# A change to a kernel

A Trainium2 kernel in raw Bass. Each change is traced through the code before it is run; then its result is given, and at the end why.

## The inputs

From the reference program:

~~~python
D_MODEL = 2048
BATCH = 1
SEQ = 512
DEPTH = 1
CHUNK = 64
Q_BLOCK = 128
N_MIXERS = 3
N_HEADS = 4
HEAD_DIM = 256
ATTN_WIDTH = N_HEADS * HEAD_DIM
DIFF_QK_DIM = HEAD_DIM // 2
D_FF = -(-8 * D_MODEL // (3 * 256)) * 256
RMS_EPS = 1e-6
DIFF_EPS = 1e-5
ALIBI_MAX_EXP = 8.0
HI = lax.Precision.HIGHEST
kernel_name = "chunk_causal_hybrid_fox_stickbreak_diffattn"
_drawn_inputs = setup_inputs
def setup_inputs(seed: int = 0) -> dict:
    key = jax.random.key(seed)
    keys = jax.random.split(key, 20)
    D, H, A = D_MODEL, N_HEADS, ATTN_WIDTH
    n_fox = len(range(0, DEPTH, N_MIXERS))
    n_sb = len(range(1, DEPTH, N_MIXERS))
    n_diff = len(range(2, DEPTH, N_MIXERS))
    def nrm(i, shape, scale):
        return jax.random.normal(keys[i], shape, jnp.float32) * scale
    return {
        "x": nrm(0, (BATCH, SEQ, D), 1.0),
        "norm_mix": 1.0 + nrm(1, (DEPTH, D), 0.02),
        "fox_w_in": nrm(2, (n_fox, D, 3 * A + H), D ** -0.5),
        "fox_b_f": 2.0 + nrm(3, (n_fox, H), 0.5),
        "fox_w_out": nrm(4, (n_fox, A, D), A ** -0.5),
        "sb_w_in": nrm(5, (n_sb, D, 3 * A), D ** -0.5),
        "sb_w_out": nrm(6, (n_sb, A, D), A ** -0.5),
        "diff_w_in": nrm(7, (n_diff, D, 3 * A), D ** -0.5),
        "diff_lambda_q1": nrm(8, (n_diff, DIFF_QK_DIM), 0.1),
        "diff_lambda_k1": nrm(9, (n_diff, DIFF_QK_DIM), 0.1),
        "diff_lambda_q2": nrm(10, (n_diff, DIFF_QK_DIM), 0.1),
        "diff_lambda_k2": nrm(11, (n_diff, DIFF_QK_DIM), 0.1),
        "diff_subln": 1.0 + nrm(12, (n_diff, HEAD_DIM), 0.02),
        "diff_w_out": nrm(13, (n_diff, A, D), A ** -0.5),
        "norm_ffn": 1.0 + nrm(14, (DEPTH, D), 0.02),
        "ffn_w_gate_up": nrm(15, (DEPTH, D, 2 * D_FF), D ** -0.5),
        "ffn_w_down": nrm(16, (DEPTH, D_FF, D), D_FF ** -0.5),
        "final_norm": 1.0 + nrm(17, (D,), 0.02),
    }
def setup_inputs(seed=0):
    import zlib
    import numpy as np
    out = dict(_drawn_inputs(seed))
    spreads = {}
    factors = {'norm_mix': 4.331, 'norm_ffn': 4.0, 'final_norm': 2.822}
    for name, (base, spread) in spreads.items():
        noise = np.random.default_rng([zlib.crc32(name.encode()), seed]).standard_normal(out[name].shape)
        drawn = base * np.exp(spread * noise) if base else spread * noise
        out[name] = __import__('jax').numpy.asarray(drawn.astype(out[name].dtype))
    for name, factor in factors.items():
        out[name] = (out[name] * factor).astype(out[name].dtype)
    return out
~~~

## The kernel

This version passes the check below. Parts that the changes do not touch are left out, as marked.

~~~python
from contextlib import ExitStack
import concourse.bass as bass
from concourse import mybir
F32 = mybir.dt.float32
F32R = mybir.dt.float32r
ALU = mybir.AluOpType
ACT = mybir.ActivationFunctionType
AX = mybir.AxisListType.X
P = 128
SLAB = 2048
RAW = 3
RING = 2
# ... lines 13 to 18 left out
class At:
    def __init__(self, off, per=0, i=0):
        assert per % (RAW * RING) == 0
        self.off, self.per, self.i = off, per, i
        self.raw, self.ring = off % RAW, off % RING
    def count(self, more=0):
        return self.per * self.i + (self.off + more)
    def landed(self):
        return (16 * (self.per // RAW)) * self.i + 16 * (self.off // RAW + 1)
    def plus(self, j):
        return At(self.off + j, self.per, self.i)
HALF = 256
QK8 = 8
# ... lines 32 to 38 stand in the diff
class Unit:
    def __init__(self, r, u):
        self.r, self.u = r, u
        self.nth = u - PLAIN if r is None else u
        self.first = 8 + 7 * self.nth if r is None else 7 * u
    def part(self, e):
        return counted(G0_PARTS, G_PARTS, self.r, self.first + e + 1)
    def product(self, e):
        return counted(G0_PARTS, G_PARTS, self.r, self.first + e + 1)
    def sums(self, j):
        return counted(2, 8, self.r, 2 * self.nth + j)
    def added_by_dma(self):
        return 16 if self.r is None else 64 * self.r + 16 * (1 + self.nth + 1)
    def combined(self, j):
        return counted(6, 24, self.r, 6 * self.nth + j)
    def copied(self, j):
        return counted(2, 8, self.r, 2 * self.nth + j)
    def taken(self, j):
        return counted(3, 12, self.r, 3 * self.nth + j)
    def silu_before(self):
        return counted(4, 4, self.r, self.u)
    def acts(self):
        return counted(4, 4, self.r, self.u)
    def next(self):
        return Unit(self.r, self.u + 1)
class Down:
    def __init__(self, r, j):
# ... lines 66 to 72 stand in the diff
        return Down(self.r, self.j + 1)
    def count(self, e):
# ... lines 75 to 80 stand in the diff
        return counted(7, 7, self.r, e)
    def batch(self):
        return 16 if self.r is None else 16 * self.r + 32
LOADS_0 = {("plain", 0): (2, 1), ("plain", 1): (3, 1), ("plain", 2): (4, 1), ("plain", 3): (5, 1),
           ("plain", 4): (0, 1), ("plain", 5): (1, 1), ("plain", 6): (4, 2), ("plain", 7): (5, 2),
           ("B11", 3): (2, 2), ("B12", 3): (3, 2), ("B22", 3): (4, 3), ("B21", 3): (5, 3)}
SLOT_LOADS_0 = (1, 1, 2, 2, 3, 3)
SLOT_LOADS = (2, 2, 2, 2, 4, 4)
SLOTS = {"B11": (0, 2), "B12": (1, 3), "B22": (4, 4), "B21": (5, 5)}
def fox_layer(nc, x, norm_mix, w_in, b_f, w_out, norm_ffn, w_gu, w_down, norm_out, out):
    _, S, D = x.shape
# ... lines 92 to 94 left out
    F = w_down.shape[1]
# ... lines 96 to 100 left out
    G = 4
    GROUPS = F // P // G
    FFN = 3 * G
    SCALE = HD ** -0.5
    FIRST_WO = PER_HEAD * H
    FIRST_FFN = FIRST_WO + 2 * NC
    SLABS = FIRST_FFN + FFN * GROUPS
    TRI = NT * (NT + 1) // 2 * P
    assert S == BANK and ND * P == SLAB and NC == NT == G == 4 and NH == 2 and GROUPS * G * P == F
    assert FIRST_FFN % RING == 0 and SCALE == 2.0 ** -4
# ... lines 111 to 123 left out
    with ExitStack() as ctx:
        def sb(name, shape, dt=F32):
            return ctx.enter_context(nc.sbuf_tensor(name, shape, dt))
        def sem(name):
            return ctx.enter_context(nc.semaphore(name))
# ... lines 129 to 136 left out
        gain_out = placed("gain_out", 56, [P, D])
        scratch = placed("scratch", 104, [P, NT, BANK])
        pack = [placed(f"pack{i}", kb, [P, 1, 8 * HALF]) for i, kb in enumerate((16, 48))]
        down_slot = [placed(f"down_slot{i}", kb, [P, PAIRS, BANK]) for i, kb in enumerate((0, 120, 184, 192, 128, 8))]
        OPERAND_AT = (32, 136, 144, 96, 112, 40, 24)
        operand = [[placed(f"operand{e}_{n}", kb + 4 * part, [P, PAIRS, HALF], F32R) for part, n in enumerate(("hi", "lo"))]
                   for e, kb in enumerate(OPERAND_AT)]
        operand_raw = [placed(f"operand{e}_raw", kb + 4, [P, PAIRS, HALF]) for e, kb in enumerate(OPERAND_AT)]
# ... lines 145 to 191 left out
        pairs = sb("pairs", [P, 2])
# ... lines 193 to 214 left out
        PART_OF = ("B11", "B11", "B11", "B21", "B12", "B22", "B11")
        UNIT_BANKS = ((0, 1, 2, 3), (4, 7, 5, 6))
        def bank_of(at, which):
            return UNIT_BANKS[0 if at.r is None else (at.u + 1) % 2][which]
# ... lines 219 to 225 left out
        def ring(r, part, n):
            at = (n + G0_PARTS) % 2 if r is None else n % 2
            return split[part][:, 0, at * PART:(at + 1) * PART]
        def parts(r, more):
            return counted(G0_PARTS, G_PARTS, r, more)
        def place(r, name, i):
            if (name, i) in LOADS_0 and r is None:
                return LOADS_0[name, i]
            n = SLOTS[name][i % 2]
            before = i - G if r is None else i
            return n, (SLOT_LOADS_0[n] if r is None else 0) + (before // 2 if n < 4 else before) + 1
        def wait_loaded(eng, r, name, i):
            n, nth_load = place(r, name, i)
            eng.wait_ge(part_in[n], 16 * nth_load if r is None else (16 * SLOT_LOADS[n]) * r
                        + 16 * (SLOT_LOADS_0[n] + nth_load))
        EIGHTHS = (0, 3, 4, 5, 2, 6, 7)
# ... lines 242 to 248 stand in the diff
            return down_slot[down_place(dn, name)][:, 0:dn.pairs, :].rearrange("p q n -> p (q n)")
        def wait_down_loaded(eng, dn, name):
            n = down_place(dn, name)
# ... lines 252 to 257 left out
        def down_banks(dn, which):
            first = BANK_PAIRS[(2 * dn.j + which) % 4]
            return ps[:, first:first + 2, :]
        DOWN_SEVEN = ((0, 0, 0, 1), (1, 1, 1, 1), (0, 0, 1, -1), (1, 0, 1, 1), (0, 1, 1, -1), (2, 0, 0, 1), (0, 1, 0, 1))
        def y_pair(dn, e):
            _, half, second, _ = DOWN_SEVEN[e]
            cb = dn.j + 2 * second
            return xres[:, 2 * half:2 * half + 2, cb * BANK:(cb + 1) * BANK]
        def is_last(r):
            return isinstance(r, int) and r == GROUPS - 2
        LAST_UNIT = Unit(GROUPS - 2, G - 1)
        x_in = [sem(f"x_in{i}") for i in range(NT)]
        gain_in = sem("gain_in")
# ... lines 271 to 319 left out
        t_lo = sem("t_lo")
        highs_read = sem("highs_read")
        product = sem("product")
# ... lines 323 to 330 left out
        a_done = sem("a_done")
# ... lines 332 to 345 left out
        d_sum = sem("d_sum")
        d_hi = sem("d_hi")
        d_lo = sem("d_lo")
# ... lines 349 to 354 stand in the diff
        def pad(part):
            return oT[0][:, part * 4:(part + 1) * 4, :].rearrange("p a b -> p (a b)").rearrange(
                "p (k n) -> p k n", n=P)
# ... lines 358 to 380 left out
        def wait_used(eng, at):
# ... lines 382 to 384 left out
            elif n < FIRST_FFN:
                cb, second = divmod(n - FIRST_WO, 2)
                if second:
# ... lines 388 to 395 left out
        def _(sp):
            def load(at, view, source, first=False):
                if not first:
                    sp.wait_ge(lo_ready, at.count(1 - RAW))
# ... lines 400 to 402 left out
            def load_head(h):
                at = At(0, PER_HEAD, h)
                for j in range(PER_HEAD):
                    a = at.plus(j)
                    col = h * HD + ((j // NH) * A + (j % NH) * P)
                    load(a, tile_of(a, P), w_in_v[:, :, bass.ds(col, P)],
                         first=isinstance(h, int) and j < RAW)
            for tb in range(NT):
                sp.dma_start(xres[:, tb, :], x_v[:, tb, :]).then_inc(x_in[tb], 16)
                if tb == 0:
                    sp.dma_start(gain[:], norm_mix.rearrange("a d -> (a d)").partition_broadcast(P)
                                 ).then_inc(gain_in, 16)
# ... lines 415 to 417 left out
            sp.dma_start(bf_all[:], b_f.rearrange("a h -> (a h)").partition_broadcast(P)).then_inc(bf_in, 16)
            load_head(0)
            with sp.Fori(1, H) as h:
# ... lines 421 to 427 left out
            def load_part(r, name, i):
                n, _ = place(r, name, i)
                if name == "plain":
                    up, second, u = i % 4 >= 2, i % 2, 1 + i // 4
                else:
                    up, second, u = name in ("B12", "B22"), name in ("B21", "B22"), i
                col = u * P + up * F if r is None else (G * P) * r + (G * P + u * P + up * F)
                sp.dma_start(slot(n).rearrange("p (k n) -> p k n", n=P),
                             w_gu_v[:, QK8 * second:QK8 * second + QK8, bass.ds(col, P)]).then_inc(part_in[n], 16)
# ... lines 437 to 439 left out
            def load_after(at):
                more = G - at.u - 1 if is_last(at.r) else 2
                if more > 1:
                    sp.wait_ge(t_lo, at.part(4))
                    load_part(at.r, "B12", at.u + 2)
                if at.r is None:
                    store_pack(0, 0, 4)
                elif at.u == 0:
                    store_pack(2 * at.r + 1, 1, 8 * at.r + 8)
                elif at.u == 2:
                    store_pack(2 * at.r + 2, 0, 8 * at.r + 12)
                if more:
                    sp.wait_ge(t_lo, at.part(5))
                    load_part(at.r, "B22", at.u + 1)
                    sp.wait_ge(t_lo, at.part(6))
                    load_part(at.r, "B21", at.u + 1)
                if more > 1:
                    load_part(at.r, "B11", at.u + 2)
            def load_down(dn, name):
                second = name in ("B21", "B22")
                cb = dn.j + (2 if name in ("B12", "B22") else 0)
                n = down_place(dn, name)
                sp.dma_start(down_slot[n][:, 0:dn.pairs, :],
                             w_down_v[:, bass.ds(dn.first_pair, dn.pairs), int(second), cb * BANK:(cb + 1) * BANK]
                             ).then_inc(down_in[n], 16)
            def load_operand(dn, e):
                sp.dma_start(operand_raw[e][:, 0:dn.pairs, :],
                             a_load[:, bass.ds(dn.first_pair, dn.pairs), EIGHTHS[e], :]).then_inc(operand_in[e], 16)
            def load_after_down(dn):
                last = isinstance(dn.r, int) and dn.r == LAST_BATCH
                more = 1 - dn.j if last else 2
                then = dn.next()
                def operands(*es):
                    if dn.j == 1 and more:
                        for e in es:
                            sp.wait_ge(d_product, dn.count(e) + 1)
                            load_operand(then, e)
                operands(0, 1, 2)
                if more:
                    sp.wait_ge(d_lo, dn.count(4) + 1)
                    load_down(then, "B22")
                if more > 1:
                    load_down(then.next(), "B12")
                operands(3, 4)
                if more:
                    sp.wait_ge(d_lo, dn.count(6) + 1)
                    load_down(then, "B21")
                if more > 1:
                    load_down(then.next(), "B11")
                operands(5, 6)
# ... lines 490 to 493 left out
            for n, name, i in ((1, "B11", 3), (2, "B12", 3), (3, "plain", 6), (4, "plain", 7), (6, "B12", 4),
                               (7, "B22", 3), (8, "B21", 3)):
                sp.wait_ge(t_lo, n)
# ... lines 497 to 500 left out
            sp.wait_ge(t_lo, at.part(4))
            load_part(None, "B12", 5)
            store_pack(0, 0, 4)
            sp.wait_ge(t_lo, at.part(5))
            load_part(None, "B22", 4)
            sp.wait_ge(t_lo, at.part(6))
            load_part(None, "B21", 4)
            load_part(None, "B11", 5)
            with sp.Fori(0, GROUPS - 2) as r:
                for u in range(G):
                    load_after(Unit(r, u))
            for u in range(G):
                load_after(Unit(GROUPS - 2, u))
            at, first, second = LAST_UNIT, Down(None, 0), Down(None, 1)
            for which in range(2):
                sp.wait_ge(stored[which], 16 * (GROUPS - which))
            sp.wait_ge(product, at.product(0))
            load_down(first, "B11")
            load_operand(first, 0)
            sp.wait_ge(product, at.product(1))
            load_down(first, "B12")
            load_operand(first, 1)
            sp.wait_ge(product, at.product(2))
# ... lines 524 to 548 stand in the diff
                    sp.dma_start(out_v[:, tb, q * BANK:(q + 1) * BANK], y(tb, q)).then_inc(out_done, 16)
            sp.wait_ge(out_done, 16 * NT * NC)
        @block.gpsimd
        def _(pool):
# ... lines 553 to 572 left out
            for norm in range(2):
                for tb in range(NT):
# ... lines 575 to 578 left out
                    else:
                        pool.wait_ge(sq_done, NT + NT * NC * norm - NT + tb + 1)
                        step(nc.gpsimd.tensor_tensor(out=pairs[:], in0=sumsq[:, tb, 0:2], in1=sumsq[:, tb, 2:4],
                                                     op=ALU.add))
                        step(nc.gpsimd.tensor_tensor(out=v1, in0=pairs[:, 0:1], in1=pairs[:, 1:2], op=ALU.add))
# ... lines 584 to 587 left out
                    if tb == 0:
                        pool.wait_ge(gain_in, 16 * (norm + 1))
# ... lines 590 to 594 left out
            def part_by_dma(at, j, into, other, done):
                if at.r is not None or j:
                    pool.wait_ge(part_turns, counted(2, 8, at.r, 2 * at.nth + j))
# ... lines 598 to 600 left out
            def unit_sums(at):
                pool.wait_ge(t_sum, at.sums(1))
                wait_loaded(pool, at.r, "B22", at.u)
                part_by_dma(at, 0, "B12", "B22", added3)
                pool.wait_ge(t_lo, at.part(2))
                wait_loaded(pool, at.r, "B21", at.u)
                part_by_dma(at, 1, "B11", "B21", added4)
            unit_sums(Unit(None, PLAIN))
            with pool.Fori(0, GROUPS - 2) as r:
                for u in range(G):
                    unit_sums(Unit(r, u))
            for u in range(G):
                unit_sums(Unit(GROUPS - 2, u))
            pool.wait_ge(part_turns, 2 * (GROUPS * G - PLAIN))
            def add_by_dma(dn, i):
                if dn.r is not None or dn.j or i:
                    pool.wait_ge(turns, counted(4, 4, dn.r, 2 * dn.j + i))
                into, other = (("B12", "B22"), ("B11", "B21"))[i]
                if i:
                    pool.wait_ge(d_lo, dn.count(2) + 1)
                else:
                    pool.wait_ge(d_sum, dn.sums(1))
                wait_down_loaded(pool, dn, other)
                nc.gpsimd.tensor_tensor(out=turn_of[:], in0=half[:], in1=half[:], op=ALU.add).then_inc(turns, 1)
                pool.dma_start(down_part(dn, into), down_part(dn, other), accum_op=ALU.add
                               ).then_inc((d_added3, d_added4)[i], 16)
# ... lines 627 to 636 stand in the diff
                    pool.wait_ge(sq_done, squared(q, tile))
                    block_of = y(2 * half_of + tile, cb)
                    nc.gpsimd.tensor_tensor(out=block_of, in0=block_of, in1=gain_out[:, cb * BANK:(cb + 1) * BANK],
                                            op=ALU.mult).then_inc(weighted, 1)
# ... lines 641 to 645 left out
            last = Down(LAST_BATCH, 0)
            add_by_dma(last, 0)
            add_by_dma(last, 1)
            pool.wait_ge(gain_in, 16 * 3)
# ... lines 650 to 652 left out
            add_by_dma(last.next(), 0)
            weigh(3)
            add_by_dma(last.next(), 1)
# ... lines 656 to 669 left out
        def _(act):
            def split_hi(at, first=False):
# ... lines 672 to 674 left out
                nc.scalar.activation(split[0][:, at.ring, :], raw[:, at.raw, :], ACT.Copy).then_inc(hi_ready, 1)
            def take_hT(norm, tb, chunks=range(NC)):
                for q in chunks:
                    act.wait_ge(h_turned, 4 * NT * norm + 4 * tb + q + 1)
                    nc.scalar.activation(turned_to(0, norm, tb, q),
                                         ps[:, turned(norm, tb, q)[0], :].rearrange("p (c t) -> p c t", t=P),
                                         ACT.Copy).then_inc(hT_hi, 1)
            def scale(norm, tb):
                act.wait_ge(rstd_ready, NT * norm + tb + 1)
                for q in range(OWN[norm], NC):
                    if tb:
                        act.wait_ge(h_turned, 4 * NT * norm + 4 * tb + q - 3)
                    nc.scalar.activation(tmp[:, q, :], y(tb, q), ACT.Copy,
# ... lines 688 to 694 left out
            def take_v(h):
                for b in range(2):
                    act.wait_ge(vt_done, 2 * h + (b + 1))
                    nc.scalar.activation(v[0][:, 2 * b:2 * b + 2, :],
                                         ps[:, PVB[b], :].rearrange("p (t d) -> p t d", d=HD),
                                         ACT.Copy).then_inc(v_hi, 1)
            def take_pT(h):
                for b in range(PT_BANKS):
                    act.wait_ge(pt_done, PT_BANKS * h + (b + 1))
                    nc.scalar.activation(pT[0][:, b * BANK:b * BANK + pt_cols[b]], ps[:, SC[b], 0:pt_cols[b]],
                                         ACT.Copy).then_inc(pt_hi, 1)
            def take_o(h):
                for d in range(NH):
                    act.wait_ge(pv_done, NH * h + (d + 1))
                    nc.scalar.activation(oT[0][:, h * NH + d, :], ps[:, PVB[d], :], ACT.Copy).then_inc(o_hi, 1)
            def take_qk(h, at, j):
                wait_used(act, at.plus(j))
                nc.scalar.activation(qk[j // NH][0][:, j % NH, :], ps[:, PROJ[j % 2], :], ACT.Copy,
                                     scale=SCALE if j < NH else 1.0).then_inc(qk_hi, 1)
            def head(at, h, before=None):
                fresh = before is None
                if not fresh:
# ... lines 717 to 720 left out
                if not fresh:
# ... lines 722 to 724 left out
                if not fresh:
# ... lines 726 to 732 left out
                for j in range(VV):
                    wait_used(act, at.plus(QK + j))
                    nc.scalar.activation(vT[:, j, :], ps[:, PROJ[j % 2], :], ACT.Copy).then_inc(v_taken, 1)
# ... lines 736 to 751 left out
            for r in range(4):
                nc.scalar.activation(pad(0)[:, :, r::32], wf[:], ACT.Copy).then_inc(pad_hi, 1)
# ... lines 754 to 783 left out
            act.dma_start(gain[:], norm_ffn.rearrange("a d -> (a d)").partition_broadcast(P)).then_inc(gain_in, 16)
            def square(count, cb, tb, scratch):
                act.wait_ge(added, count)
# ... lines 787 to 808 left out
            def finish(tb):
                act.wait_ge(rstd_ready, NT * 2 + tb + 1)
                for cb, q in ((2, 0), (3, 4)):
                    act.wait_ge(weighted, (8 if q else 0) + tb + 1)
                    nc.scalar.activation(y(tb, cb), y(tb, cb), ACT.Copy,
                                         scale=rstd[:, tb:tb + 1]).then_inc(out_act, 1)
            def part_hi(r, n, source):
                if r is None and n < 2:
                    wait_used(act, At(FIRST_FFN))
                else:
                    act.wait_ge(highs_read, parts(r, n - 1))
                    act.wait_ge(t_lo, parts(r, n - 1))
                nc.scalar.activation(ring(r, 0, n), source, ACT.Copy).then_inc(t_hi, 1)
# ... lines 822 to 824 left out
            def sum_hi(at, e):
                if e == 4:
                    act.wait_ge(added3, at.added_by_dma())
                elif e == 6:
                    act.wait_ge(added4, at.added_by_dma())
                else:
                    act.wait_ge(t_sum, at.sums(e))
                part_hi(at.r, at.first + e, slot(place(at.r, PART_OF[e], at.u)[0]))
            def copy_first(at):
                act.wait_ge(product, at.product(0))
                if at.r is None:
                    act.wait_ge(a_done, PLAIN)
                else:
                    act.wait_ge(combined, at.combined(-5))
                nc.scalar.activation(ps[:, bank_of(at, 3), :], ps[:, bank_of(at, 0), :],
                                     ACT.Copy).then_inc(q_copied, 1)
            def copy_second(at):
                act.wait_ge(product, at.product(1))
                if at.r is not None:
                    act.wait_ge(combined, at.combined(-2))
                nc.scalar.activation(qq[:], ps[:, bank_of(at, 1), :], ACT.Copy).then_inc(q_copied, 1)
            def take_left(out, bank):
                nc.scalar.activation(out, ps[:, bank, 0:HALF], ACT.Copy).then_inc(x_taken, 1)
            def take_gate_before(at):
                act.wait_ge(product, at.product(-1))
# ... lines 850 to 853 left out
            def copy_plain(f, source):
                act.wait_ge(a_done, f + 1)
                nc.scalar.activation(pack[f // 2][:, 0, (0, 6 * HALF, 0)[f]:(0, 6 * HALF, 0)[f] + S], source,
                                     ACT.Copy).then_inc(a_copied, 1)
            def unit(at):
                end = is_last(at.r) and at.u == G - 1
                if at.r is not None:
# ... lines 861 to 863 left out
                if at.r is not None:
# ... lines 865 to 868 left out
                plain_hi(at.r, at.first + 3, "B21", at.u)
# ... lines 870 to 872 left out
                act.wait_ge(product, at.product(3))
                act.wait_ge(a_done, at.acts())
# ... lines 875 to 878 left out
                act.wait_ge(product, at.product(5))
                take_left(cc[:, 0:HALF], bank_of(at, 2))
                if end:
                    down_hi(Down(None, 0), 0)
                    split_operand(Down(None, 0), 0)
                else:
                    sum_hi(at.next(), 1)
            def down_hi(dn, e):
                if e in (1, 2):
                    act.wait_ge(d_sum, dn.sums(e))
                elif e == 4:
                    act.wait_ge(d_added3, dn.added_by_dma())
                elif e == 6:
# ... lines 892 to 894 left out
                if dn.r is None and dn.j == 0 and e < 2:
                    act.wait_ge(product, LAST_UNIT.product((5, 6)[e]))
                else:
                    act.wait_ge(d_highs, dn.count(e) - 1)
                    act.wait_ge(d_lo, dn.count(e) - 1)
                nc.scalar.activation(down_ring(dn, 0, e), down_part(dn, DOWN_OF[e]), ACT.Copy).then_inc(d_hi, 1)
            def split_operand(dn, e):
# ... lines 902 to 913 stand in the diff
                                         accum_out=sumsq[:, tb, cb:cb + 1]).then_inc(sq_done, 1)
            def down(dn):
                last = isinstance(dn.r, int) and dn.r == LAST_BATCH
                end = last and dn.j == 1
                then = dn.next()
                def operands_of(batch, e):
# ... lines 920 to 925 stand in the diff
                operands_of(now, 6)
                down_hi(dn, 4)
                operands_of(later, 0)
                down_hi(dn, 5)
                operands_of(later, 1)
                if last:
                    square_y(4 * dn.j)
                down_hi(dn, 6)
                operands_of(later, 2)
                if last:
                    square_y(4 * dn.j + 1)
                if not end:
                    down_hi(then, 0)
                    operands_of(later, 3)
                    if last:
                        square_y(4 * dn.j + 2)
                    down_hi(then, 1)
                    operands_of(later, 4)
                if last and not end:
                    square_y(4 * dn.j + 3)
            def sum_piece(i):
                c = slice(i * S, (i + 1) * S)
                act.wait_ge(s_sum, 6 * i + 3)
                nc.scalar.activation(S1[0][:, c], sy[:], ACT.Copy).then_inc(s_hi, 1)
                act.wait_ge(s_sum, 6 * i + 5)
                nc.scalar.activation(S2[0][:, c], sy[:], ACT.Copy).then_inc(s_hi, 1)
                act.wait_ge(s_sum, 6 * i + 6)
                act.wait_ge(s_lo, 3 * i + 2)
                nc.scalar.activation(S3[0][:, c], qq[:], ACT.Copy).then_inc(s_hi, 1)
            def fourth_piece(i):
# ... lines 956 to 958 left out
                nc.scalar.activation(S4[0][:, i * S:(i + 1) * S], qq[:], ACT.Copy).then_inc(s_hi, 1)
# ... lines 960 to 971 left out
            act.wait_ge(product, 2)
# ... lines 973 to 976 left out
            act.wait_ge(product, 6)
# ... lines 978 to 980 left out
            act.wait_ge(product, 8)
# ... lines 982 to 984 left out
            with act.Fori(0, GROUPS - 2) as r:
                for u in range(G):
                    unit(Unit(r, u))
            for u in range(G):
                unit(Unit(GROUPS - 2, u))
            first = Down(None, 0)
            split_operand(first, 1)
            take_gate_before(LAST_UNIT.next())
            gate_before(LAST_UNIT.next())
# ... lines 994 to 1007 stand in the diff
            square_y(7)
            finish(2)
            finish(3)
        @block.vector
        def _(dve):
            def split_lo(at):
                dve.wait_ge(hi_ready, at.count(1))
# ... lines 1015 to 1024 left out
            def normalise(norm, tb):
                dve.wait_ge(rstd_ready, NT * norm + tb + 1)
                if tb == 0:
                    dve.wait_ge(gain_in, 16 * (norm + 1))
# ... lines 1029 to 1070 left out
            def head(at, h, head_col, before=None):
                fresh = before is None
                if not fresh:
# ... lines 1074 to 1079 left out
                if not fresh:
# ... lines 1081 to 1083 left out
                if not fresh:
# ... lines 1085 to 1087 left out
                if not fresh:
# ... lines 1089 to 1150 left out
            def add(count, cb, bank, tb):
                dve.wait_ge(y_done, count)
# ... lines 1153 to 1176 left out
            def finish(tb):
                dve.wait_ge(rstd_ready, NT * 2 + tb + 1)
                dve.wait_ge(gain_in, 16 * 3)
                nc.vector.scalar_tensor_tensor(y(tb, 1), y(tb, 1), rstd[:, tb:tb + 1], gain_out[:, BANK:2 * BANK],
# ... lines 1181 to 1184 left out
            def part_lo(r, n, source):
                dve.wait_ge(t_hi, parts(r, n + 1))
                if r is None and n < 2:
                    wait_used(dve, At(FIRST_FFN))
                else:
                    dve.wait_ge(product, parts(r, n - 1))
                nc.vector.tensor_tensor(ring(r, 1, n), source, f32(ring(r, 0, n)), ALU.subtract).then_inc(t_lo, 1)
# ... lines 1192 to 1198 left out
            def first_sum(at):
                dve.wait_ge(t_lo, at.part(0))
                wait_loaded(dve, at.r, "B12", at.u)
                sum_of(at, "B11", "B12")
            def second_sum(at):
                dve.wait_ge(t_lo, at.part(1))
# ... lines 1205 to 1215 left out
            def plain_out(f, into):
                dve.wait_ge(silu_done, f + 1)
                if f:
                    dve.wait_ge(product, 4 * f)
                else:
                    wait_used(dve, At(FIRST_FFN + 1))
                nc.vector.tensor_tensor(into, ps[:, GU[f % 2][1], :], into, ALU.mult).then_inc(a_done, 1)
# ... lines 1223 to 1228 left out
                packed(which, 2, 0, 1, ALU.subtract)
            def second_of_pair(which, steps):
                packed(which, 3, 1, 7, ALU.subtract)
                dve.wait_ge(pack_step, steps + 2)
# ... lines 1233 to 1239 stand in the diff
                if not odd:
                    dve.wait_ge(stored[which], 16 * at.r + 16)
# ... lines 1242 to 1247 stand in the diff
                else:
                    first_of_pair(which, 0)
            def unit(at):
                end = is_last(at.r) and at.u == G - 1
                unit_lo(at, 1)
                second_sum(at)
                if at.r is not None:
                    gate_right_before(at)
                    unit_lo(at, 2)
                    act_before(at)
                else:
# ... lines 1259 to 1261 left out
                    second_of_pair(0, 0)
                    unit_lo(at, 2)
                unit_lo(at, 3)
                if at.r is None:
                    dve.wait_ge(a_copied, 3)
                    first_of_pair(1, 4)
                dve.wait_ge(product, at.product(2))
# ... lines 1269 to 1274 left out
                dve.wait_ge(product, at.product(4))
                combine(qq[:], qq[:], bank(at, 0), ALU.subtract)
                unit_lo(at, 6)
                dve.wait_ge(a_done, at.acts())
                dve.wait_ge(combined, at.combined(3))
                combine(cc[:, HALF:S], qq[:, 0:HALF], qq[:, HALF:S], ALU.add)
                if not end:
                    unit_lo(at.next(), 0)
                    first_sum(at.next())
                dve.wait_ge(x_taken, at.taken(2))
                add_right(cc[:, 0:HALF], bank_of(at, 2))
                if end:
                    down_lo(Down(None, 0), 0)
                    operand_low(Down(None, 0), 0)
            def down_lo(dn, e):
                dve.wait_ge(d_hi, dn.count(e) + 1)
                if dn.r is None and dn.j == 0 and e < 2:
                    dve.wait_ge(product, LAST_UNIT.product((5, 6)[e]))
                else:
                    dve.wait_ge(d_product, dn.count(e) - 1)
                nc.vector.tensor_tensor(down_ring(dn, 1, e), down_part(dn, DOWN_OF[e]), f32(down_ring(dn, 0, e)),
                                        ALU.subtract).then_inc(d_lo, 1)
            def down_sum(dn, i):
                other = ("B12", "B22")[i]
                wait_down_loaded(dve, dn, other)
                dve.wait_ge(d_lo, dn.count(i) + 1)
                x1 = down_part(dn, "B11")
                nc.vector.tensor_tensor(x1, x1, down_part(dn, other), ALU.add).then_inc(d_sum, 1)
            def operand_low(dn, e):
                dve.wait_ge(operand_hi, dn.operands(e) + 1)
                nc.vector.tensor_tensor(operand[e][1][:, 0:dn.pairs, :], operand_raw[e][:, 0:dn.pairs, :],
                                        f32(operand[e][0][:, 0:dn.pairs, :]), ALU.subtract).then_inc(operand_lo, 1)
            def add_y(dn, e, tiles=slice(0, 2)):
# ... lines 1308 to 1314 stand in the diff
            def down(dn):
                last = isinstance(dn.r, int) and dn.r == LAST_BATCH
                end = last and dn.j == 1
                then = dn.next()
                def operands_of(batch, e):
                    if batch is not None:
                        operand_low(batch, e)
                now, later = dn if dn.j == 0 else None, then if dn.j == 1 and not last else None
# ... lines 1323 to 1329 stand in the diff
                down_lo(dn, 3)
                operands_of(now, 6)
                add_y(dn, 2)
                down_lo(dn, 4)
                operands_of(later, 0)
                add_y(dn, 3)
                down_lo(dn, 5)
                operands_of(later, 1)
                add_y(dn, 4)
                down_lo(dn, 6)
                operands_of(later, 2)
                add_y(dn, 5)
                if not end:
                    down_lo(then, 0)
                    down_sum(then, 0)
                    operands_of(later, 3)
                    add_y(dn, 6)
            def step(out, in0, in1, op):
                nc.vector.tensor_tensor(out, in0, in1, op).then_inc(s_sum, 1)
            def low(out, source, hi, count):
                dve.wait_ge(s_hi, count)
# ... lines 1351 to 1404 left out
            with dve.Fori(0, GROUPS - 2) as r:
                for u in range(G):
                    unit(Unit(r, u))
            for u in range(G):
                unit(Unit(GROUPS - 2, u))
            first = Down(None, 0)
# ... lines 1411 to 1426 stand in the diff
            finish(1)
            add_y(last, 6, slice(1, 2))
            finish(2)
            finish(3)
        @block.tensor
        def _(pe):
# ... lines 1433 to 1451 left out
            def project(at, bank, tokens=ALL, tiles=range(ND)):
                pe.wait_ge(lo_ready, at.count(1))
# ... lines 1454 to 1495 left out
            def head(at, h, before=None):
                fresh = before is None
                if not fresh:
# ... lines 1499 to 1506 left out
                if not fresh:
# ... lines 1508 to 1552 left out
            pe.wait_ge(lo_ready, wo.count(2))
# ... lines 1554 to 1567 left out
            def half(cb, part, tb):
                pe.wait_ge(lo_ready, wo.plus(2 * cb + part).count(1))
# ... lines 1570 to 1574 left out
                elif tb == NT - 1:
# ... lines 1576 to 1587 left out
            def early(at, bank, h, tiles=range(ND)):
                pe.wait_ge(lo_ready, at.count(1))
# ... lines 1590 to 1592 left out
            def plain_part(n, bank, second):
# ... lines 1594 to 1596 left out
                if n == 6:
                    pe.wait_ge(a_done, 1)
                out = ps[:, bank, :].rearrange("p (h t) -> p h t", t=HALF)
                for k in range(QK8):
                    for part in range(2):
                        ins = nc.tensor.matmul(out, ring(None, 0, n)[:, k * P:(k + 1) * P], h_ffn[part][:, :, QK8 * second + k, :],
                                               start=second == 0 and k == 0 and part == 0, stop=False)
                ins.then_inc(highs_read, 1)
                pe.wait_ge(t_lo, n + 1)
                for k in range(QK8):
                    ins = nc.tensor.matmul(out, ring(None, 1, n)[:, k * P:(k + 1) * P], h_ffn[0][:, :, QK8 * second + k, :],
                                           start=False, stop=second == 1 and k == QK8 - 1)
                ins.then_inc(product, 1)
            def half_product(at, e):
# ... lines 1611 to 1619 left out
                pe.wait_ge(t_lo, at.part(e))
# ... lines 1621 to 1624 left out
                ins.then_inc(product, 1)
            def unit(at):
                first = at.r is None
# ... lines 1628 to 1632 left out
                if first:
                    pe.wait_ge(a_done, 2)
# ... lines 1635 to 1642 left out
                    pe.wait_ge(s_lo, 16)
                half_product(at, 5)
                pe.wait_ge(combined, at.combined(3))
                half_product(at, 6)
# ... lines 1647 to 1660 stand in the diff
                            for part in parts_of_s:
                                ins = nc.tensor.matmul(
                                    banks[:, tile, :], operand[e][part][:, i, tile * P:(tile + 1) * P],
                                    down_ring(dn, part_of_t, e)[:, i * BANK:(i + 1) * BANK],
                                    start=fresh and not part_of_t and i == 0 and part == 0,
                                    stop=ends and i == dn.pairs - 1, skip_group_check=True)
                    return ins
                if by_tile:
                    pe.wait_ge(d_lo, dn.count(e) + 1)
                    for tile in range(2):
                        passes(0, range(2), [tile], False)
                        passes(1, range(1), [tile], True).then_inc(d_product, 1)
                    return
                passes(0, range(2), range(2), False).then_inc(d_highs, 1)
                pe.wait_ge(d_lo, dn.count(e) + 1)
                passes(1, range(1), range(2), True).then_inc(d_product, 1)
# ... lines 1677 to 1688 left out
            with pe.Fori(0, GROUPS - 2) as r:
                for u in range(G):
                    unit(Unit(r, u))
            for u in range(G):
                unit(Unit(GROUPS - 2, u))
# ... lines 1694 to 1703 stand in the diff
_INS = ["x", "norm_mix", "fox_w_in", "fox_b_f", "fox_w_out", "norm_ffn", "ffn_w_gate_up", "ffn_w_down", "final_norm"]
def kernel(**inputs):
    import numpy as _np
    import concourse.bacc as _bacc
# ... lines 1708 to 1720 left out
~~~

## The check

Each version is built for the chip and then run in the instruction-level simulator with its race detector on. The run must end, and the outputs must be finite and agree with the reference within bounds. A version can fail by a data race, a semaphore race, a deadlock, NaN or inf, wrong values, a read of memory that it has not written, or a refusal by the build. The simulator fills memory that was never written with NaN and refuses most reads of bytes that still belong to an earlier tile.

## Change 1, to the kernel above

~~~diff
--- before.py
+++ after.py
@@ -32,7 +32,8 @@
 PART = 1024
 PLAIN = 3
 G0_PARTS, G_PARTS = 15, 28
-PAIRS_0, PAIRS = 2, 4
+PAIRS_0, PAIRS, PAIRS_LAST = 3, 4, 3
+LAST_BATCH = 4
 SEVENS = 14
 def counted(first, per, r, more):
     return more if r is None else per * r + (first + more)
@@ -66,7 +67,7 @@
         if j == 2:
             r, j = 0 if r is None else r + 1, 0
         self.r, self.j = r, j
-        self.pairs = PAIRS_0 if r is None else PAIRS
+        self.pairs = PAIRS_0 if r is None else PAIRS_LAST if isinstance(r, int) and r == LAST_BATCH else PAIRS
         self.width = self.pairs * BANK
         self.first_pair = 0 if r is None else PAIRS * r + PAIRS_0
     def next(self):
@@ -75,6 +76,10 @@
         return counted(SEVENS, SEVENS, self.r, 7 * self.j + e)
     def sums(self, i):
         return counted(4, 4, self.r, 2 * self.j + i)
+    def adds(self, i):
+        return counted(12, 12, self.r, 6 * self.j + i)
+    def seeded(self):
+        return counted(2, 2, self.r, self.j + 1)
     def added_by_dma(self):
         return 16 * (self.j + 1) if self.r is None else 32 * self.r + (32 + 16 * (self.j + 1))
     def operands(self, e):
@@ -242,7 +247,7 @@
         DOWN_SLOTS = {"B11": (0, 2), "B12": (1, 3), "B22": (4, 4), "B21": (5, 5)}
         DOWN_OF = ("B11", "B11", "B11", "B22", "B12", "B21", "B11")
         BANK_PAIRS = (4, 6, 0, 2)
-        LAST_BATCH = (GROUPS * G // 2 - PAIRS_0) // PAIRS - 1
+        assert PAIRS_0 + PAIRS * LAST_BATCH + PAIRS_LAST == GROUPS * G // 2
         def down_place(dn, name):
             return DOWN_SLOTS[name][dn.j]
         def down_part(dn, name):
@@ -349,6 +354,7 @@
         d_highs = sem("d_highs")
         d_product = sem("d_product")
         y_added = sem("y_added")
+        d_seeded = sem("d_seeded")
         block = ctx.enter_context(nc.Block())
         def tmp_row(tb):
             return tmp[:, :, :].rearrange("p a b -> p (a b)")[:, p_at[tb]:p_at[tb] + (tb + 1) * P]
@@ -524,25 +530,25 @@
             load_down(first, "B22")
             load_operand(first, 2)
             load_operand(first, 3)
-            sp.wait_ge(product, at.product(4))
+            sp.wait_ge(product, at.product(3))
+            load_down(first, "B21")
+            sp.wait_ge(t_lo, at.part(6))
+            load_operand(first, 4)
+            load_operand(first, 5)
+            sp.wait_ge(product, at.product(6))
+            load_operand(first, 6)
             load_down(second, "B11")
             load_down(second, "B12")
-            sp.wait_ge(product, at.product(5))
-            load_down(first, "B21")
-            load_operand(first, 5)
-            sp.wait_ge(t_lo, at.part(6))
-            load_operand(first, 4)
-            sp.wait_ge(product, at.product(6))
-            load_operand(first, 6)
+            load_after_down(first)
             store_pack(GROUPS * G // 2 - 1, 1, 4 * (GROUPS * G // 2))
+            load_after_down(second)
             sp.wait_ge(stored[1], 16 * GROUPS)
-            load_after_down(first)
-            load_after_down(second)
-            with sp.Fori(0, LAST_BATCH) as r:
+            with sp.Fori(0, LAST_BATCH - 1) as r:
                 for j in range(2):
                     load_after_down(Down(r, j))
-            for j in range(2):
-                load_after_down(Down(LAST_BATCH, j))
+            for r in (LAST_BATCH - 1, LAST_BATCH):
+                for j in range(2):
+                    load_after_down(Down(r, j))
             for tb in range(NT):
                 for q, ready, count in ((2, out_act, 1), (1, out_dve, 1), (0, out_dve, 2), (3, out_act, 2)):
                     sp.wait_ge(ready, 2 * tb + count)
@@ -627,10 +633,13 @@
             for j in range(2):
                 for i in range(2):
                     add_by_dma(Down(None, j), i)
-            with pool.Fori(0, LAST_BATCH) as r:
+            with pool.Fori(0, LAST_BATCH - 1) as r:
                 for j in range(2):
                     for i in range(2):
                         add_by_dma(Down(r, j), i)
+            for j in range(2):
+                for i in range(2):
+                    add_by_dma(Down(LAST_BATCH - 1, j), i)
             def weigh(q):
                 half_of, cb = COMPLETE[q]
                 for tile in range(2):
@@ -902,12 +911,19 @@
                 act.wait_ge(operand_in[e], dn.batch())
                 nc.scalar.activation(operand[e][0][:, 0:dn.pairs, :], operand_raw[e][:, 0:dn.pairs, :],
                                      ACT.Copy).then_inc(operand_hi, 1)
+            def seed(dn):
+                act.wait_ge(d_product, dn.count(0) + 1)
+                if dn.r is None and dn.j == 0:
+                    act.wait_ge(a_done, GROUPS * G)
+                else:
+                    act.wait_ge(y_added, dn.adds(0))
+                nc.scalar.activation(down_banks(dn, 2), down_banks(dn, 0), ACT.Copy).then_inc(d_seeded, 1)
             def square_y(q):
                 half_of, cb = COMPLETE[q]
                 dn = Down(LAST_BATCH, q // 4)
                 for tile in range(2):
                     tb = 2 * half_of + tile
-                    act.wait_ge(y_added, dn.count(3 + q % 4) + 1 + (tile if q == 7 else 0))
+                    act.wait_ge(y_added, dn.adds(3 + q % 4) + (tile if q == 7 else 0))
                     if q:
                         act.wait_ge(sq_done, squared(q, tile) - NT)
                     nc.scalar.activation(scratch[:, tb, :], y(tb, cb), ACT.Square,
@@ -920,6 +936,7 @@
                     if batch is not None:
                         split_operand(batch, e)
                 now, later = dn if dn.j == 0 else None, then if dn.j == 1 and not last else None
+                seed(dn)
                 down_hi(dn, 2)
                 operands_of(now, 5)
                 down_hi(dn, 3)
@@ -994,14 +1011,15 @@
             down_hi(first, 1)
             for e in range(2, 5):
                 split_operand(first, e)
-            act.dma_start(gain_out[:], norm_out.partition_broadcast(P)).then_inc(gain_in, 16)
             for j in range(2):
                 down(Down(None, j))
-            with act.Fori(0, LAST_BATCH) as r:
+            with act.Fori(0, LAST_BATCH - 1) as r:
                 for j in range(2):
                     down(Down(r, j))
-            for j in range(2):
-                down(Down(LAST_BATCH, j))
+            act.dma_start(gain_out[:], norm_out.partition_broadcast(P)).then_inc(gain_in, 16)
+            for r in (LAST_BATCH - 1, LAST_BATCH):
+                for j in range(2):
+                    down(Down(r, j))
             square_y(6)
             finish(0)
             finish(1)
@@ -1233,7 +1251,7 @@
                 packed(which, 4, 3, 0, ALU.subtract)
                 dve.wait_ge(pack_step, steps + 3)
                 packed(which, 5, 4, 6, ALU.add)
-            def act_before(at):
+            def act_before(at, sums=True):
                 which = ((at.u - 1) % G) // 2
                 odd = at.u % 2 == 0
                 at_pair = 6 * HALF if odd else 0
@@ -1242,6 +1260,8 @@
                 dve.wait_ge(silu_done, at.silu_before())
                 nc.vector.tensor_tensor(pack[which][:, 0, at_pair:at_pair + S], ga[:], cc[:],
                                         ALU.mult).then_inc(a_done, 1)
+                if not sums:
+                    return
                 dve.wait_ge(a_done, at.acts())
                 if odd:
                     second_of_pair(which, 8 * at.r + (4 if at.u == 0 else 8 if at.u == 2 else 12))
@@ -1308,7 +1328,7 @@
                 which, _, _, sign = DOWN_SEVEN[e]
                 dve.wait_ge(d_product, dn.count(e) + 1 + (tiles == slice(1, 2)))
                 if e == 3:
-                    dve.wait_ge(y_added, dn.count(e))
+                    dve.wait_ge(y_added, dn.adds(2))
                 part = y_pair(dn, e)[:, tiles, :]
                 nc.vector.tensor_tensor(part, part, down_banks(dn, which)[:, tiles, :],
                                         ALU.add if sign > 0 else ALU.subtract).then_inc(y_added, 1)
@@ -1323,7 +1343,6 @@
                 down_lo(dn, 1)
                 operands_of(now, 4)
                 down_sum(dn, 1)
-                add_y(dn, 0)
                 down_lo(dn, 2)
                 operands_of(now, 5)
                 add_y(dn, 1)
@@ -1411,16 +1430,18 @@
             down_sum(first, 0)
             operand_low(first, 1)
             gate_right_before(LAST_UNIT.next())
-            act_before(LAST_UNIT.next())
+            act_before(LAST_UNIT.next(), sums=False)
             for e in range(2, 4):
                 operand_low(first, e)
-            for j in range(2):
-                down(Down(None, j))
-            with dve.Fori(0, LAST_BATCH) as r:
+            down(first)
+            second_of_pair(1, 4 * (GROUPS * G // 2) - 3)
+            down(Down(None, 1))
+            with dve.Fori(0, LAST_BATCH - 1) as r:
                 for j in range(2):
                     down(Down(r, j))
-            for j in range(2):
-                down(Down(LAST_BATCH, j))
+            for r in (LAST_BATCH - 1, LAST_BATCH):
+                for j in range(2):
+                    down(Down(r, j))
             last = Down(LAST_BATCH, 1)
             finish(0)
             add_y(last, 6, slice(0, 1))
@@ -1647,14 +1668,14 @@
             def down_product(dn, e, by_tile=False):
                 which = DOWN_SEVEN[e][0]
                 banks = down_banks(dn, which)
-                fresh = e in (0, 1, 5)
+                fresh = e < 2
                 if dn.j == 0:
                     pe.wait_ge(operand_lo, dn.operands(e) + 1)
                 pe.wait_ge(d_hi, dn.count(e) + 1)
-                if e == 5 and dn.r is None and dn.j == 0:
-                    pe.wait_ge(a_done, GROUPS * G)
-                if dn.r is not None or dn.j or e > 1:
-                    pe.wait_ge(y_added, dn.count((-1, 0, 1, 2, 3, 0, 5)[e]))
+                if e == 2 or e == 5:
+                    pe.wait_ge(d_seeded, dn.seeded())
+                elif dn.r is not None or dn.j or e > 1:
+                    pe.wait_ge(y_added, dn.adds((-1, 0, 0, 1, 2, 0, 4)[e]))
                 def passes(part_of_t, parts_of_s, tiles, ends):
                     for i in range(dn.pairs):
                         for tile in tiles:
@@ -1694,10 +1715,13 @@
             for j in range(2):
                 for e in range(7):
                     down_product(Down(None, j), e)
-            with pe.Fori(0, LAST_BATCH) as r:
+            with pe.Fori(0, LAST_BATCH - 1) as r:
                 for j in range(2):
                     for e in range(7):
                         down_product(Down(r, j), e)
+            for j in range(2):
+                for e in range(7):
+                    down_product(Down(LAST_BATCH - 1, j), e)
             for j in range(2):
                 for e in range(7):
                     down_product(Down(LAST_BATCH, j), e, by_tile=j == 1 and e == 6)
~~~

### Trace

1. The diff, hunk by hunk.
   - `PAIRS_0` goes 2→3, `PAIRS_LAST`=3, `LAST_BATCH`=4.
   - `Down.pairs` gets a short last batch.
   - `adds` counts 6 per `Down` for `y_added`; `seeded` counts the new semaphore `d_seeded`.
   - An assert on the pair total replaces the `LAST_BATCH` formula.
   - Sync queue: first `load_down`/`load_operand` waits reordered, last `store_pack` moved behind `load_after_down(first)`, one batch peeled from the loop.
   - GpSimd: one batch peeled.
   - Scalar: `seed` copies PSUM bank pair `which` 0 to pair 2; `square_y` counts altered; `gain_out` load moved later; peel.
   - Vector: `act_before(sums=False)`, `add_y` for e=0 removed, `second_of_pair(1, 4 * (GROUPS * G // 2) - 3)` placed after `down(first)`; peel.
   - Tensor: e=5 no longer `fresh`, new waits; peel.

2. Shapes. D_FF = 22·256 = 5632, so F/P = 44, GROUPS = 11 and there are 22 pairs. 3 + 4·4 + 3 = 22, so the assert holds. `first_pair` is 0, then 3, 7, 11, 15, then 19 for r=4; 19+3 = 22, in bounds. The runtime `r` in the loops covers 0..2, batches 3 and 4 are peeled, and only the literal 4 takes `PAIRS_LAST`. A first-batch operand takes 3 KiB of its 4 KiB place and a down slot 6 of 8 KiB. The earlier tenants of those bytes are in left-out lines.

3. `y_added` counts. Adds now run for e=1..6, so `adds(k)` means that the product e=k of this `Down` is added. Tensor waits are: e=0 `adds(-1)` (previous e=5 added), e=1 `adds(0)`, e=3 `adds(1)`, e=4 `adds(2)`, e=6 `adds(4)`. Each covers the last reader of its bank pair: e=3 overwrites pair 1 after e=1 was added, e=4 pair 0 after e=2, e=6 pair 0 after e=4. `square_y` waits for adds(3..6), plus one for the split last add. These agree.

4. Does `seed` collide with anything in PSUM? For j=0, pair 0 is banks 4,5 and pair 2 is banks 0,1; for j=1 they are banks 0,1 and 4,5. `seed` waits `d_product` for e=0, and then `y_added` ≥ `adds(0)`, which includes the previous e=6 add, the last read of those banks. Tensor e=2 and e=5 both wait for `d_seeded` ≥ `seeded()`. e=1 uses the third pair. For the very first `Down` the wait is `a_done` ≥ 44, the same value that guarded e=5 before. No collision.

5. Does e=5 without start accumulate? The Trainium skill's PSUM page says ScalarE writes neither set nor clear `has_written`, and a matmul without `first_mm` adds where the bit is set. Banks 4,5 (j=1) and 0,1 (later j=0) had full 512-column products from e=0 of the preceding `Down`, so their bits are set. For the first `Down`, banks 0,1 were used by unit products that `copy_first` and `copy_second` read over the whole bank. The sum is P0+P5, added to y half 0, second 0, where e=0 and e=5 both went before. Algebra is kept.

6. Vector read-after-write on y: e=3 after e=2 waits `adds(2)`; e=4 after e=1 is ordered through the tensor wait on `adds(2)`. Closed.

7. `act_before(LAST_UNIT.next(), sums=False)`. Here r=9, u=4, so `odd` is true and `which` = 3//2 = 1. It raises `a_done` and returns before the branch that calls `second_of_pair`. That call is made later by hand, so its `steps` argument has to match what the branch would have given: 8·9 + 12 = 84. The hand-written argument is 4·22 − 3 = 85. Is 85 harmless?

8. Count `pack_step`. The sequence in `second_of_pair` is `packed(which, 3, ...)`, wait `steps + 2`, `packed(which, 4, ...)`, wait `steps + 3`, `packed(which, 5, ...)`. `first_of_pair` shows one call, `packed(which, 2, ...)`. So a pair makes four calls. The body of `packed` is left out, but the store counts pin it: `store_pack(0, 0, 4)`, `store_pack(2r+1, 1, 8r+8)`, `store_pack(2r+2, 0, 8r+12)` and the last at 4·22 = 88 all step by 4 per pair, one per call.
   - First pair: `second_of_pair(0, 0)`; the first call has made 1, then `packed` 3 makes 2, and the wait is for 2. Exact.
   - Second pair: `steps`=4; 5, then 6, the wait is for 6. Exact.
   - Middle, r=4, u=2: `steps`=40; 41, then 42, the wait is for 42. Exact.
   - Last pair: 21 pairs complete give 84. The first call of pair 21 was made by `act_before` with u=4 odd's predecessor, `unit` u=3, giving 85. After `down(first)`, `packed(1, 3, ...)` gives 86. The wait is for 85 + 2 = 87.

9. Can anything else raise `pack_step` to 87? The next increment is `packed(which, 4, ...)`, on the same Vector queue behind that wait. VectorE is strict FIFO by the skill's TensorE page, and the waiting sequencer does not pass on. Any larger per-call increment would contradict the store counts in step 8. The Vector engine therefore never leaves this wait.

10. Consequences. `down(Down(None, 1))` on Vector is never reached, so `down_lo` of its e=1 does not come. The sync queue's `store_pack(..., 88)` never gets 88, and its `load_after_down(second)` stays behind it. Scalar and Tensor run into `d_sum` and `d_lo` waits of the second `Down`.

11. Is `down(first)` itself reachable before that? Its `seed` needs `a_done` 44, raised by `act_before` before `down(first)`; d_hi of e=0,1 precede the seed; loads of B22, B21 and operands 4 to 6 wait on `product` and `t_lo` of the last unit, behind the `stored` waits for the earlier pairs. The sync queue's `load_after_down(first)` waits `d_lo` counts 5 and 7 that Vector raises inside `down(first)`. So Vector does arrive at the bad wait.

12. The remaining places: the `gain_out` load moved later still precedes every wait for 48 on `gain_in`, since `weigh` and `finish` come in the last batch. The earlier B21 and operand loads land on places whose old readers are partly left out; a race there is possible, not shown. The off-by-one in `steps` is certain on every schedule, so the forecast is a hang on Vector at `pack_step` ≥ 87.

Verdict before the run: it deadlocks (chance of passing: 4 in 100).

### Result

The version deadlocked.

~~~text
DeadlockException: Deadlock detected!
simulate(): machine quiescent with 19 timeline(s) still parked — deadlock:
  Core 0: DVE waits for an instruction of its own.
  The program has branches, so an instruction said to be still to come may never run.
  Core 0: DVE is stuck at I-3590 (TensorTensor, kernel.py:1244): pack_step (Sem174) is 86 and must be >= 87. DVE I-3590 (TensorTensor, kernel.py:1244) would add 1, but DVE is stuck at it; 1 more instruction would add to it.
  Core 0: PE is stuck at I-7451 (Matmult, kernel.py:1683): d_lo (Sem201) is 8 and must be >= 9. DVE I-3595 (TensorTensor, kerne
~~~

## Trying a fix

Steps 7 to 9 found it: `pack_step` is 86 and the second wait of `second_of_pair` asks 85 + 2 = 87, which only Vector itself could add. PE's `d_lo` 8 against 9 follows, as in step 10. The argument must be 84, four times the 21 finished pairs.

~~~diff
--- before.py
+++ after.py
@@ -1435,5 +1435,5 @@
                 operand_low(first, e)
             down(first)
-            second_of_pair(1, 4 * (GROUPS * G // 2) - 3)
+            second_of_pair(1, 4 * (GROUPS * G // 2) - 4)
             down(Down(None, 1))
             with dve.Fori(0, LAST_BATCH - 1) as r:
~~~

With 84 the waits ask 86 and 87, which the two calls before them supply, and the third call brings 88 for the last store. The late call reads the pack after `down(first)`, whose seed waited for `a_done` 44, so that order holds. The patch adds no new access. A fault in the later batches, such as the seeded banks or the short last batch, could still show, but the printed counts agree, so passing is likely. Chance of passing: 83 in 100.

The patched version passed the check.

The patched version passed, which confirms 84 as the base and shows no second fault; it was not run on a chip. The patch cures the fault, gives up nothing of the change, and needs no printed line mended elsewhere. One slip in the try: `dve.wait_ge(pack_step, steps + 2)` is the first printed wait of `second_of_pair`, not the second. The untouched hunks were not tested one by one.

## Why change 1 failed

The deciding rule comes from the code: an engine cannot pass a wait that only the waiting instruction and its own later ones can meet. Before the change, `act_before` passed `8 * at.r + 12` itself, so the base followed the trip. The Trainium skill's page on debugging hangs names an unsatisfiable semaphore wait as a cause, so the chip would hang too.

The trace in hindsight. The forecast was right. Step 8 decided it, with the 84 against 85 of step 7; steps 9 and 10 gave the self-wait and the missing `d_lo`, and the message bears both out. One word of step 3 is false. It says that e=3 "overwrites" pair 1, but `fresh = e < 2`, so e=3, e=4 and e=6 add to what their banks hold. The waits it lists still stand, and the forecast does not rest on that word. Step 8 inferred one increment per `packed` call from the store counts, because the body is left out; the message agrees. Step 12 left open a race on the B21 and operand places; the patched version keeps those load lines and no race was reported there.

To carry over. When a call is moved out of a branch and its counter base is rewritten by hand, recompute the old argument at that trip and compare each wait inside with the increments that can come without passing that wait. Look also for any wait that the early return skips, and check whether other waits still give its order.
